# Decoder step: convolution block, MLPs and windowed attention with key-value caches

A Trainium2 kernel in Tile, and a series of changes to it. Each change is traced through the code, then its result is given.

The kernel takes 320 token columns (256 of a sequence and 64 new ones) through a convolution block, an MLP, an attention block and a second MLP. Each dense weight product is three matmuls in `mm3`, over high and low parts that `split` and `split_in` make on the Scalar and Vector engines. In the attention block every step is added to `todo` with a position, the list is sorted by position, and `Stream.run` emits it in that order; the `post` of a step with matmuls is emitted after the next step that has matmuls, and weight halves are split three ahead. The keys and values of the widest cache go through `spread` in pieces: `fetch` loads a slot on `sp`, `mult` scales it on `pool`, and `total` reduces it on `dve`. Waits between engines are generated from the accesses in the order in which they are emitted, and tiles of one tag share `bufs` slots.

## The inputs

The reference program's inputs, by name, type and shape:

~~~text
x_prompt: float32 [1, 256, 2048]
x_sample: float32 [8, 8, 2048]
state_conv: float32 [1, 8, 30, 2048]
cache_kv_w128: float32 [1, 8, 128, 2, 8, 128]
cache_kv_w512: float32 [1, 8, 512, 2, 8, 128]
cache_kv_w2048: float32 [1, 8, 2048, 2, 8, 128]
norm_mix: float32 [2, 2048]
norm_mlp: float32 [2, 2048]
norm_final: float32 [2048]
conv_w_pw1: float32 [1, 2048, 4096]
conv_b_pw1: float32 [1, 4096]
conv_w_dw: float32 [1, 31, 2048]
conv_b_dw: float32 [1, 2048]
conv_ln_g: float32 [1, 2048]
conv_ln_b: float32 [1, 2048]
conv_w_pw2: float32 [1, 2048, 2048]
conv_b_pw2: float32 [1, 2048]
attn_w_qkv: float32 [1, 2048, 9216]
attn_w_o: float32 [1, 1024, 2048]
mlp_w1: float32 [2, 2048, 8192]
mlp_w2: float32 [2, 8192, 2048]
~~~

## The kernel

This version passes the check below. Parts that the changes do not touch are left out, as marked.

~~~python
from contextlib import ExitStack
import concourse.bass as bass
import concourse.tile as tile
from concourse import library_config
from concourse import mybir
from concourse._compat import with_exitstack
import concourse._compat as _compat
def _warn_once_fixed(msg, *args, **kwargs):
    kwargs.pop("level", None)
    pass
_compat.warn_once_per_call_stack = _warn_once_fixed
_compat.log.warn_once_per_call_stack = _warn_once_fixed
try:
    import concourse.bass as _b
    _b.log.warn_once_per_call_stack = _warn_once_fixed
except Exception:
    pass
F32 = mybir.dt.float32
F32R = mybir.dt.float32r
BF = mybir.dt.bfloat16
AF = mybir.ActivationFunctionType
OP = mybir.AluOpType
AX = mybir.AxisListType
D = 2048
KB = D // 128
SEQ = 256
NB = 8
NS = 8
T = SEQ + NB * NS
H = 8
G = 3
CW = 31
HALO = CW - 1
SEG = HALO + 8
NSEG = T // 8
RMS_EPS = 1e-6
LN_EPS = 1e-5
NEG = -1e30
SCALE = 128 ** -0.5
WINDOWS = (128, 512, 2048)
DILATIONS = (1, 4, 16)
QKV_ORDER = ((0, 2), (2, 0), (2, 1), (2, 2), (1, 0), (1, 1), (1, 2), (0, 0), (0, 1))
NKEY = 768
NPE = 640
NNEW = 192
HA = 6
PE_FIRST = 2
V_MIX = (0, 16)
V_MLP = (32, 48)
V_FIN = 64
V_BPW1 = 80
V_BDW = 112
V_LNG = 128
V_LNB = 144
V_BPW2 = 160
V_N = 176
C_ID = 0
C_I2 = 128
C_SEL = 192
C_MN = 200
C_N = C_MN + NNEW
B_ID = 0
B_MS = 128
B_MP = B_MS + NPE
B_N = B_MP + 1152
CV_TAPS = {14: (11, 12), 15: (11, 12)}
@with_exitstack
def decoder_step(ctx: ExitStack, tc: tile.TileContext, I, O):
    nc = tc.nc
    pe, act, dve, pool, sp = nc.tensor, nc.scalar, nc.vector, nc.gpsimd, nc.sync
    consts = ctx.enter_context(tc.tile_pool(name="consts", bufs=1))
    rings = ctx.enter_context(tc.tile_pool(name="rings", bufs=3))
    small = ctx.enter_context(tc.tile_pool(name="small", bufs=2))
    big = ctx.enter_context(tc.tile_pool(name="big", bufs=1))
    tmps = [tc.tile_pool(name="tmp", bufs=2)]
    tmp = tmps[0].__enter__()
    psum = ctx.enter_context(tc.tile_pool(name="psum", bufs=3, space=bass.MemoryType.PSUM))
    x = consts.tile([128, KB, T], F32, name="x")
    vecs = consts.tile([128, V_N], F32, name="vecs")
    act.dma_start(vecs[:, :V_BPW1], I["vecs"][:, :V_BPW1])
    pool.load_library(library_config.all_libraries[10])
    ones = consts.tile([128, 128], F32, name="ones")
    pool.memset(ones, 1.0)
    cst = consts.tile([128, C_N], F32, name="cst")
    ident = cst[:, C_ID:C_ID + 128]
    i2 = cst[:, C_I2:C_I2 + 64]
    sel = cst[:, C_SEL:C_SEL + 8]
    def vec(o):
        return vecs[:, o:o + 1]
    def mm_tile():
        return psum.tile([128, 512], F32, name="mm", bufs=3)
    def s_tile():
        return psum.tile([128, 512], F32, name="s", bufs=3)
    def o_tile():
        return psum.tile([128, 1024], F32, name="o", bufs=1)
    def load(src, units=16):
        raw = rings.tile([128, 2048], F32, name="raw", bufs=4)
        sp.dma_start(raw[:, :units * 128], src)
        return raw
    def split(raw, u0, units):
        n = units * 128
        wh = rings.tile([128, 1024], F32R, name="wh", bufs=4)
        wl = rings.tile([128, 1024], F32R, name="wl", bufs=4)
        r = raw[:, u0 * 128:u0 * 128 + n]
        act.activation(wh[:, :n], r, AF.Copy)
        dve.tensor_sub(wl[:, :n], r, wh[:, :n])
        return wh, wl
    class Chunk:
        def __init__(self, src, units=16):
            self.raw, self.units, self.parts = load(src, units), units, {}
        def part(self, p):
            if p not in self.parts:
                self.parts[p] = split(self.raw, 8 * p, min(8, self.units - 8 * p))
            return self.parts[p]
        def __getitem__(self, u):
            wh, wl = self.part(u // 8)
            c = (u % 8) * 128
            return wh[:, c:c + 128], wl[:, c:c + 128]
    def mm3(ps, w, xh, xl, start, stop):
        wh, wl = w
        pe.matmul(ps, wh, xh, start=start, stop=False)
        pe.matmul(ps, wh, xl, start=False, stop=False)
        pe.matmul(ps, wl, xh, start=False, stop=stop)
    def split_in(hi, lo, src, scale=None):
        if scale is None:
            act.activation(hi, src, AF.Copy)
            dve.tensor_sub(lo, src, hi)
        else:
            act.activation(hi, src, AF.Copy, scale=scale)
            dve.scalar_tensor_tensor(lo, src, scale, hi, op0=OP.mult, op1=OP.subtract)
    tiny = consts.tile([128, 2], F32, name="tiny")
    def rsqrt(out, v, after=None, temps=None):
        if after is not None:
            act.activation(tiny[:, 0:1], after, AF.Sqrt)
        s, y = temps or (tmp.tile([128, T], F32, name="q", bufs=2) for _ in range(2))
        act.activation(s, v, AF.Sqrt)
        if after is not None:
            act.activation(tiny[:, 1:2], s[:, :1], AF.Sigmoid)
        dve.reciprocal(y, s)
        dve.tensor_mul(s, y, y)
        dve.scalar_tensor_tensor(s, s, -0.5, v, op0=OP.mult, op1=OP.mult)
        dve.scalar_tensor_tensor(out, s, 1.5, y, op0=OP.add, op1=OP.mult)
    def tokens(acc, n, eps):
        ps = s_tile()
        rs = small.tile([128, 4, 4], F32, name="rs", bufs=1)
        v, y, u, w = (rs[:, i, :3] for i in range(4))
        dve.memset(rs, 1.0)
        for i in range(3):
            m = min(128, T - 128 * i)
            pe.matmul(ps[:m, i:i + 1], acc[:, 128 * i:128 * i + m], ones[:, :1], start=True, stop=True)
        dve.tensor_scalar(rs[:, 0, :2], ps[:, :2], 1.0 / n, eps, op0=OP.mult, op1=OP.add)
        dve.tensor_scalar(rs[:64, 0, 2:3], ps[:64, 2:3], 1.0 / n, eps, op0=OP.mult, op1=OP.add)
        act.activation(u, v, AF.Sqrt)
        dve.reciprocal(y, u)
        dve.tensor_mul(u, y, y)
        dve.scalar_tensor_tensor(w, u, -0.5, v, op0=OP.mult, op1=OP.mult)
        dve.scalar_tensor_tensor(u, w, 1.5, y, op0=OP.add, op1=OP.mult)
        dg = tmp.tile([128, T], F32, name="q", bufs=2)
        for i in range(3):
            m = min(128, T - 128 * i)
            dve.tensor_scalar(dg[:m, 128 * i:128 * i + m], ident[:m, :m], u[:m, i:i + 1], None, op0=OP.mult)
        pr = s_tile()
        for i in range(3):
            m = min(128, T - 128 * i)
            pe.matmul(pr[:, 128 * i:128 * i + m], ones[:m], dg[:m, 128 * i:128 * i + m], start=True, stop=True)
        return pr[:, :T]
    class Norm:
        def __init__(self, gain):
            self.gain = gain
            self.acc = small.tile([128, T], F32, name="acc", bufs=1)
            self.n = 0
        def add(self, kb, sq=None, eng=dve):
            if self.n == 0:
                act.activation(self.acc, x[:, kb], AF.Square)
            else:
                if sq is None:
                    sq = tmp.tile([128, T], F32, name="sq", bufs=2)
                act.activation(sq, x[:, kb], AF.Square)
                eng.tensor_add(self.acc, self.acc, sq)
            self.n += 1
        def split(self, kb, hi, lo):
            split_in(hi[:, kb], lo[:, kb], x[:, kb], vec(self.gain + kb))
        def finish(self, temps=None):
            ps = s_tile()
            pe.matmul(ps[:, :T], ones, self.acc, start=True, stop=True)
            v, *rest = temps or [tmp.tile([128, T], F32, name="sg", bufs=2)]
            dve.tensor_scalar(v, ps[:, :T], 1.0 / D, RMS_EPS, op0=OP.mult, op1=OP.add)
            self.r = small.tile([128, T], F32, name="r", bufs=1)
            rsqrt(self.r, v, temps=rest)
    def weave(a, b):
        i = j = 0
        while i < len(a) or j < len(b):
            if j * len(a) <= i * len(b) and j < len(b) or i == len(a):
                b[j]()
                j += 1
            else:
                a[i]()
                i += 1
    if True:
        xh = big.tile([128, KB, T], F32R, name="bh")
        xl = big.tile([128, KB, T], F32R, name="bl")
        ah = big.tile([128, KB, T], F32R, name="ah")
        al = big.tile([128, KB, T], F32R, name="al")
# ... lines 204 to 222 left out
        with tc.tile_pool(name="conv", bufs=1) as conv:
            w1 = {j: Chunk(I["pw1"][2 + j]) for j in (1, 0)}
            wdw = conv.tile([128, KB * CW], F32, name="wdw")
            sp.dma_start(wdw, I["wdw"])
            sts = {}
            def state(f):
                q = f // 4
                if q not in sts:
                    sts[q] = conv.tile([128, 4, NB * HALO], F32, name="st", bufs=2)
                    sp.dma_start(sts[q], I["st"][:, 4 * q:4 * q + 4])
                return sts[q][:, f % 4].rearrange("p (b r) -> p b r", b=NB)
            state(0)
            r0 = small.tile([128, T], F32, name="r", bufs=1)
            act.activation(r0, pr, AF.Copy)
            for kb in range(KB):
                t = conv.tile([128, T], F32, name="pacc", bufs=4)
# ... lines 239 to 241 left out
            d = big.tile([128, KB, T], F32, name="bh")
            stats = o_tile()
            gates = []
            negm = conv.tile([128, T], F32, name="negm")
            wbuf = big.tile([128, 3, NSEG, SEG], F32, name="bl")
            def glu_steps(f):
                box = {}
                def half(j, k):
                    def go():
                        if f == 0:
                            if k == 0:
                                box[j] = conv.tile([128, T], F32, name="pacc", bufs=4)
# ... lines 254 to 264 left out
                def gate():
                    box["s"] = sg = tmp.tile([128, T], F32, name="sg", bufs=2)
                    gates.append(sg)
                    act.activation(sg, box[1], AF.Sigmoid, bias=vec(V_BPW1 + KB + f))
                def rest():
                    gl = conv.tile([128, HALO + T], F32, name="gl", bufs=2)
# ... lines 271 to 285 left out
            def dw(f, k):
                return wdw[:, f * CW + k:f * CW + k + 1]
            def seg(a):
                return a.rearrange("p (a b) -> p a b", b=8)
            def tap_steps(fs):
# ... lines 291 to 293 left out
                def win(f, k):
                    return wbuf[:, f % 3, :, k:k + 8]
                def begin():
                    for f in fs:
                        box[f] = s_tile()
                        box["p", f] = pa = conv.tile([128, T], F32, name="pacc", bufs=4)
                        act.activation(seg(pa), win(f, k_pool), AF.Identity, scale=dw(f, k_pool), bias=vec(V_BDW + f))
                        if n_pe:
                            box["pe"] = mm_tile()
                            pe_taps(0, PE_FIRST)
                def pe_taps(a, b):
                    for i in range(a, min(b, n_pe)):
                        f, = fs
                        dg = conv.tile([128, 128], F32, name="dg", bufs=8)
                        act.activation(dg, ident, AF.Copy, scale=dw(f, n_dve + i))
                        pe.matmul(seg(box["pe"][:, :T]), dg, win(f, n_dve + i), start=(i == 0), stop=(i == n_pe - 1))
                def pool_taps(i):
                    n = CW - k_pool - 1
                    for k in range(k_pool + 1 + n * i // n_dve, k_pool + 1 + n * (i + 1) // n_dve):
                        for f in fs:
                            pa = box["p", f]
                            pr_ = conv.tile([128, T], F32, name="prod", bufs=4)
                            act.activation(seg(pr_), win(f, k), AF.Copy, scale=dw(f, k))
                            pool.tensor_add(pa, pa, pr_)
                def tap(k):
                    def go():
                        n = max(0, n_pe - PE_FIRST)
                        pool_taps(k)
                        pe_taps(PE_FIRST + n * k // n_dve, PE_FIRST + n * (k + 1) // n_dve)
                        for f in fs:
                            a = seg(box[f][:, :T])
                            if k:
                                dve.scalar_tensor_tensor(a, win(f, k), dw(f, k), a, op0=OP.mult, op1=OP.add)
                            elif f < 2:
                                dve.tensor_scalar(a, win(f, k), dw(f, k), None, op0=OP.mult)
                            else:
                                dve.scalar_tensor_tensor(a, win(f, k), dw(f, k), seg(negm), op0=OP.mult, op1=OP.add)
                    return go
                def end():
                    for f in fs:
# ... lines 334 to 342 left out
                        sq = tmp.tile([128, T], F32, name="sq", bufs=2)
# ... lines 344 to 353 left out
        e1 = small.tile([128, T], F32, name="acc", bufs=1)
        v = tmp.tile([128, T], F32, name="sg", bufs=2)
        t = tmp.tile([128, T], F32, name="sq", bufs=2)
# ... lines 357 to 360 left out
        rstd = small.tile([128, T], F32, name="r", bufs=1)
        rsqrt(rstd, v, gates[-1][:, :1])
        dve.tensor_mul(e1, e1, rstd)
        tb = big.tile([128, KB, T], F32, name="bl")
        ps4 = [mm_tile()[:, :T] for _ in range(3)] + [s_tile()[:, :T]]
        def pw2a(q):
            if q < 0:
                return
            w = Chunk(I["pw2a"][q])
            for j in range(4):
                kt = 4 * q + j
                for ob in range(4):
                    mm3(ps4[ob], w[4 * j + ob], ah[:, kt], al[:, kt], kt == 0, kt == KB - 1)
        for kb in range(KB):
# ... lines 375 to 377 left out
            sg = tmp.tile([128, T], F32, name=("sg", "q", "sq")[kb % 3], bufs=2)
# ... lines 379 to 384 left out
        bh = big.tile([128, KB, T], F32R, name="bh")
        bl = big.tile([128, KB, T], F32R, name="bl")
        norm = Norm(V_MLP[0])
        def pw2_out(ob, ps):
            dve.scalar_tensor_tensor(x[:, ob], ps, vec(V_BPW2 + ob), x[:, ob], op0=OP.add, op1=OP.add)
            norm.split(ob, bh, bl)
            norm.add(ob)
# ... lines 392 to 400 left out
    def product(src, hi, lo):
        w = Chunk(src)
        ps = mm_tile()[:, :T]
        for kt in range(KB):
            mm3(ps, w[kt], hi[:, kt], lo[:, kt], kt == 0, kt == KB - 1)
        return ps
    def four(src, ps4, hi, lo, norm):
        for q in range(4):
            w = Chunk(src[q])
            for j in range(4):
                kt = 4 * q + j
                if kt == KB - 1:
                    norm.finish()
                for ob in range(4):
                    mm3(ps4[ob], w[4 * j + ob], hi[:, kt], lo[:, kt], kt == 0, kt == KB - 1)
    def mlp(layer, norm, done):
        hh = big.tile([128, KB, T], F32R, name="ah")
        hl = big.tile([128, KB, T], F32R, name="al")
        for hc in range(4):
            ps4 = []
            for ob in range(KB):
# ... lines 422 to 430 left out
                t = tmp.tile([128, T], F32, name="sg", bufs=2)
                q = tmp.tile([128, T], F32, name="q", bufs=2)
# ... lines 433 to 441 left out
    def done0(ob):
        nxt.split(ob, bh, bl)
        nxt.add(ob)
    mlp(0, norm, done0)
    norm = nxt
    tmps[0].__exit__(None, None, None)
    tmp = None
    with tc.tile_pool(name="attn", bufs=1) as ap:
        oo = big.tile([128, 2, H, T], F32R, name="ah")
        oh, ol = oo[:, 0], oo[:, 1]
        zz = ap.tile([128, 2 * 1024 + 5 * 128], F32R, name="zz")
        qpad = zz[:, :2048].rearrange("p (g b c) -> p g b c", g=2, b=NB)
# ... lines 454 to 456 left out
        spread = big.tile([128, 5, 1024], F32, name="al")
        cb = ap.tile([128, B_N], BF, name="cb")
        pool.dma_start(cb, I["cb"])
        idb = cb[:, B_ID:B_ID + 128]
        B = {}
        def diag(g, c):
            z = zz[:, g * 1024 + c:g * 1024 + c + 1]
            return bass.AP(tensor=z.tensor, offset=z.offset, ap=[list(z.ap[0]), [136, 8], [1, 8]])
        class Stream:
            AHEAD = 3
            def __init__(self):
                self.todo, self.later = [], []
            def add(self, pe_, post=None, chunk=None, part=0):
                self.todo.append((pe_, post, chunk, part))
            def run(self):
                halves = []
                for _, _, c, p in self.todo:
                    if c is not None and (c, p) not in halves:
                        halves.append((c, p))
                order = []
                for c, _ in halves:
                    if c not in order:
                        order.append(c)
                nload = nsplit = 0
                def loads(upto):
                    nonlocal nload
                    while nload < min(upto, len(order)):
                        order[nload].load()
                        nload += 1
                for pe_, post, c, p in self.todo:
                    need = halves.index((c, p)) if c is not None else nsplit - 1 - self.AHEAD
                    while nsplit < min(need + 1 + self.AHEAD, len(halves)):
                        k, q = halves[nsplit]
                        loads(order.index(k) + 1)
                        k.part(q)
                        loads(order.index(k) + (5 if q == k.parts_n - 1 else 4))
                        nsplit += 1
                    if pe_ is None:
                        post()
                        continue
                    pe_()
                    last, self.later = self.later, ([post] if post is not None else [])
                    for f in last:
                        f()
                for f in self.later:
                    f()
        class Late:
            def __init__(self, src, units=16):
                self.src, self.units, self.parts, self.raw = src, units, {}, None
                self.parts_n = -(-units // 8)
            def load(self):
                self.raw = load(self.src, self.units)
            def part(self, p):
                if p not in self.parts:
                    self.parts[p] = split(self.raw, 8 * p, min(8, self.units - 8 * p))
                return self.parts[p]
            def __getitem__(self, u):
                wh, wl = self.part(u // 8)
                c = (u % 8) * 128
                return wh[:, c:c + 128], wl[:, c:c + 128]
        def softmax_tail(S, src, m, rows):
            l = small.tile([128, 1], F32, name="l")
            act.activation(S, src, AF.Exp, bias=m[:rows], accum_out=l[:rows])
            dve.reciprocal(l[:rows], l[:rows])
            act.activation(S, S, AF.Copy, scale=l[:rows])
        todo = []
        def add(pos, pe_, post=None, chunk=None, part=0):
            todo.append((pos, len(todo), (pe_, post, chunk, part)))
        E2 = {}
        slots = [0]
        def piece(kind, h, b, at):
            n = slots[0]
            slots[0] += 1
            t = spread[:, n % 4]
            def fetch():
                sp.dma_start(t, I[kind + "2"][h, b])
            def mult():
                wide = spread[:, 4]
                pool.partition_broadcast(wide, E2[kind, h, b // 4][32 * (b % 4):32 * (b % 4) + 1, :])
                pool.tensor_mul(t, t, wide)
            def total():
                if b == 0:
                    E2["sum", kind, h] = ap.tile([128, NB * NS], F32, name="t" + kind, bufs=2)
                dve.tensor_reduce(E2["sum", kind, h][:, 8 * b:8 * b + 8], t.rearrange("p (a c) -> p a c", a=8),
                                  axis=AX.X, op=OP.add)
            add(at - 2.9, None, fetch)
            add(at, None, mult)
            add(at + 4.5, None, total)
        def row(kind, h, half, src):
            r = E2[kind, h, half] = ap.tile([128, 1024], F32, name="R", bufs=2)
            for j in range(4):
                b = 4 * half + j
                sp.dma_start(r[32 * j:32 * j + 1, :], src[8 * b:8 * b + 8, :])
        def scores2(h, t0):
            def go():
                E2["qT", h] = ps = s_tile()
                pe.transpose(ps[:64, :128], B[h, 0, 2][:, SEQ:], ident)
            def post():
                q = ap.tile([64, 128], F32, name="qT")
                act.activation(q, E2["qT", h][:64, :128], AF.Copy)
                E2["q", h] = q
                row("k", h, 0, q)
            add(t0 + 6, go, post)
            add(t0 + 12, None, lambda: row("k", h, 1, E2["q", h]))
            for b in range(NB):
                piece("k", h, b, t0 + 9 + 2.2 * b)
        def side(h, t0):
            E = {}
            def step(pos, pe_, post=None, chunk=None, part=0):
                add(t0 + pos, pe_, post, chunk, part)
            def v_t(pos, g):
                def go():
                    if g == 0:
                        E["vn"] = ap.tile([128, 3, 3, 128], F32, name="vn")
                    v = B[h, 2, g]
                    E["vt", g] = ps = s_tile()
                    for kb in range(2):
                        pe.transpose(ps[:, kb * 128:kb * 128 + 128], v[:, kb * 128:kb * 128 + 128], ident)
                    pe.transpose(ps[:64, 256:384], v[:, SEQ:], ident)
                def post():
                    ps, vn = E["vt", g], E["vn"]
                    act.activation(vn[:, g, 0:2], ps[:, :256].rearrange("p (a b) -> p a b", a=2), AF.Copy)
                    act.activation(vn[:64, g, 2], ps[:64, 256:384], AF.Copy)
                step(pos, go, post)
            def q_fill():
                for g in range(2):
                    q = B[h, 0, g][:, SEQ:].rearrange("p (b s) -> p b s", b=NB)
                    act.activation(diag(g, 0), q, AF.Copy)
                    dve.tensor_sub(diag(g, 64), q, diag(g, 0))
            def new_s(pos):
                def go():
                    E["new"] = ps = s_tile()
                    for g in range(G):
                        pe.matmul(ps[:64, g * 64:g * 64 + 64], B[h, 0, g][:, SEQ:], B[h, 1, g][:, SEQ:], start=True,
                                  stop=True)
                def post():
                    E["S"] = S = ap.tile([64, NKEY + NNEW], F32, name="S")
                    E["m"] = small.tile([64, 8], F32, name="m")
                    dve.tensor_add(S[:, NKEY:], E["new"][:64, :NNEW], cst[:64, C_MN:C_MN + NNEW])
                    dve.tensor_reduce(E["m"][:, 0:1], S[:, NKEY:], axis=AX.X, op=OP.max)
                step(pos, go, post)
            def scores2_in(pos):
                def go():
                    E["s2"] = ps = s_tile()
                    pe.transpose(ps[:64, :128], E2["sum", "k", h], ident)
                def post():
                    act.activation(E["S"][:, NPE:NKEY], E["s2"][:64, :128], AF.Copy)
                    dve.tensor_reduce(E["m"][:, 3:4], E["s2"][:64, :128], axis=AX.X, op=OP.max)
                step(pos, go, post)
            def p_s(pos, i):
                n = 128 * (i + 1)
                off = B_MP + (0 if i == 0 else 384)
                gss = ((0, 1, 2),) if i == 0 else ((0, 1), (2,))
                def go():
                    E["ps", i] = both = o_tile() if i else s_tile()
                    for gs in gss:
                        c, w = gs[0] * n, len(gs) * n
                        pe.matmul(both[:, c:c + w], idb, cb[:, off + c:off + c + w], start=True, stop=False)
                        for g in gs:
                            pe.matmul(both[:, g * n:g * n + n], B[h, 0, g][:, i * 128:i * 128 + 128],
                                      B[h, 1, g][:, :n], start=False, stop=(g == gs[-1]))
                def post():
                    if i == 0:
                        sp_ = ap.tile([128, 1536], F32, name="Sp")
                        E["Sp"], E["ptp"] = sp_[:, :768], sp_[:, 768:].rearrange("p (a b) -> p a b", b=128)
                    m = small.tile([128, 1], F32, name="mx")
                    dve.tensor_reduce(m, E["ps", i][:, :3 * n], axis=AX.X, op=OP.max, negate=True)
                    softmax_tail(E["Sp"][:, :3 * n], E["ps", i][:, :3 * n], m, 128)
                step(pos, go, post)
            def p_t(pos, i, c0):
                def go():
                    E["pt", i, c0] = ps = s_tile()
                    for c in range(3):
                        pe.transpose(ps[:, c * 128:c * 128 + 128], E["Sp"][:, (c0 + c) * 128:(c0 + c + 1) * 128], ident)
                def post():
                    act.activation(E["ptp"][:, c0:c0 + 3], E["pt", i, c0][:, :384].rearrange("p (a b) -> p a b", a=3), AF.Copy)
                step(pos, go, post)
            def p_o(pos, i):
                n = i + 1
                def go():
                    E["po"] = ps = s_tile()
                    for c in range(3 * n):
                        g, kb = divmod(c, n)
                        pe.matmul(ps[:, :128], E["vn"][:, g, kb], E["ptp"][:, c], start=(c == 0), stop=(c == 3 * n - 1))
                def post():
                    cs = slice(i * 128, i * 128 + 128)
                    split_in(oh[:, h, cs], ol[:, h, cs], E["po"][:, :128])
                step(pos, go, post)
            C0 = {0: (0, 512), 2: (512, 128)}
            def qk(k, *pos):
                c = Late(I["k0"][h], 8) if k == 2 else Late(I["k1"][h, k])
                first, last = k in C0, k in (1, 2)
                c0, n = C0[k if first else 0]
                g = (1, 1, 0)[k]
                nb = 8 if k == 2 else 2
                def half(p):
                    b0 = 0 if k == 2 else (0 if first else 4) + 2 * p
                    done = last and (k == 2 or p == 1)
                    def go():
                        if first and p == 0:
                            E["qk"] = ps = s_tile()
                            pe.matmul(ps[:, :n], idb, cb[:, B_MS + c0:B_MS + c0 + n], start=True, stop=False)
                        ps = E["qk"]
                        wh, wl = c.part(p)
                        for j in range(nb):
                            pe.matmul(ps[:, :n], qpad[:, g, b0 + j], wh[:, j * n:j * n + n], start=False, stop=False)
                            pe.matmul(ps[:, :n], qpad[:, g, b0 + j], wl[:, j * n:j * n + n], start=False,
                                      stop=(done and j == nb - 1))
                        if done:
                            E["out", k] = ps
                    def post():
                        ps, S = E["out", k], E["S"]
                        act.activation(S[:, c0:c0 + n], ps[:64, :n], AF.Copy)
                        dve.tensor_add(S[:, c0:c0 + n], ps[64:128, :n], S[:, c0:c0 + n])
                        dve.tensor_reduce(E["m"][:, k:k + 1], S[:, c0:c0 + n], axis=AX.X, op=OP.max)
                    step(pos[p], go, post if done else None, c, p)
                for p in range(c.parts_n):
                    half(p)
            def s_soft():
                n = small.tile([64, 1], F32, name="mn")
                dve.tensor_reduce(n, E["m"][:, 0:4], axis=AX.X, op=OP.max, negate=True)
                softmax_tail(E["S"], E["S"], n, 64)
            def s_t(pos, t0, n):
                def go():
                    E["st", t0] = ps = s_tile()
                    for t in range(n):
                        c = (t0 + t) * 128
                        pe.transpose(ps[:, t * 64:t * 64 + 64], E["S"][:, c:c + 128], ident[:64, :64])
                def post():
                    pv = E["st", t0][:, :n * 64].rearrange("p (t c) -> p t c", t=n)
                    act.activation(pt[:, t0:t0 + n, 0:64], pv, AF.Copy)
                    dve.tensor_sub(pt[:, t0:t0 + n, 64:128], pv, pt[:, t0:t0 + n, 0:64])
                step(pos, go, post)
            def n_t(pos):
                def go():
                    E["nt"] = ps = s_tile()
                    for g in range(G):
                        c = NKEY + g * 64
                        pe.transpose(ps[:64, g * 64:g * 64 + 64], E["S"][:, c:c + 64], ident[:64, :64])
                def post():
                    E["pn"] = pn = ap.tile([64, NNEW], F32, name="pn")
                    act.activation(pn, E["nt"][:64, :NNEW], AF.Copy)
                step(pos, go, post)
            def pv(pos, t):
                if t % 2 == 0:
                    E["v", t // 2] = Late(I["v"][h, t // 2]) if t < 4 else Late(I["v0"][h], 8)
                c = E["v", t // 2]
                def go():
                    if t == 0:
                        E["o"] = o_tile()
                    for wi, w in enumerate(c.part(t % 2)):
                        for a in range(2):
                            pe.matmul(E["o"][:, a * 512:a * 512 + 512], pt[:, t], w[:, a * 512:a * 512 + 512],
                                      start=(t == 0 and wi == 0), stop=(t == 4 and wi == 1))
                step(pos, go, None, c, t % 2)
            def s_red():
                om = ap.tile([128, NB, 128], F32, name="Sp")
                E["orr"] = ap.tile([128, 128], F32, name="orr")
                dve.tensor_tensor(om, E["o"].rearrange("p (b d) -> p b d", b=NB),
                                  sel[:, :, None].to_broadcast([128, NB, 128]), op=OP.mult)
                dve.tensor_reduce(E["orr"], om.rearrange("p b d -> p d b"), axis=AX.X, op=OP.add)
            def s_out(pos):
                def go():
                    E["so"] = ps = s_tile()
                    pe.matmul(ps[:, :64], E["orr"], i2, start=True, stop=False)
                    for g in range(G):
                        pe.matmul(ps[:, :64], E["vn"][:64, g, 2], E["pn"][:, g * 64:g * 64 + 64], start=False,
                                  stop=(g == G - 1))
                def post():
                    E["os"] = ap.tile([128, 64], F32, name="os")
                    dve.tensor_copy(E["os"], E["so"][:, :64])
                    if last:
                        s_end()
                step(pos, go, post)
            def s_end():
                dve.tensor_add(E["os"], E["os"], E2["sum", "v", h])
                split_in(oh[:, h, SEQ:], ol[:, h, SEQ:], E["os"])
            last = h == H - 1
            for g in range(G):
                v_t(.3 * g, g)
            step(1.2, None, q_fill)
            new_s(2.4)
            scores2_in(2.7)
            p_s(3, 0)
            qk(0, 3.2, 4.2)
            qk(1, 5.2, 6.2)
            p_t(6.4, 0, 0)
            qk(2, 7.2)
            p_o(8.6, 0)
            p_s(9.2, 1)
            step(9.8, None, s_soft)
            p_t(13.6, 1, 0)
            p_t(13.9, 1, 3)
            s_t(14.6, 0, 5)
            n_t(14.9)
            p_o(17, 1)
            t2, dt = (13.5, 2.1) if last else (26.6, 2.2)
            step(11.5 if last else 22, None, lambda: row("v", h, 0, E["S"][:, NPE:NKEY]))
            step(11.5 if last else 30, None, lambda: row("v", h, 1, E["S"][:, NPE:NKEY]))
            for b in range(NB):
                piece("v", h, b, t0 + t2 + dt * b)
            for t in range(5):
                pv(18 + 2.2 * t, t)
            step(28.3, None, s_red)
            s_out(33.2)
            if not last:
                step(48.5, None, s_end)
        def qkv_steps(h):
            L = []
            for j in range(9):
                c = Late(I["qkv"][h, j])
                box = {}
                def quarter(q, c=c, j=j, box=box):
                    def go():
                        if q == 0:
                            box["ps"] = mm_tile()[:, :T]
                        for kt in range(4 * q, 4 * q + 4):
                            mm3(box["ps"], c[kt], bh[:, kt], bl[:, kt], kt == 0, kt == KB - 1)
                    def post():
                        r, g = QKV_ORDER[j]
                        ps = box["ps"]
                        if h == 0 and j == 0:
                            w3 = ap.tile([128, 3, T], F32, name="Sp")
                            norm.finish([w3[:, i] for i in range(3)])
                        t = ap.tile([128, T], F32, name=f"{'qkv'[r]}{g}", bufs=2 if j == 0 else 1)
                        if r == 0:
                            dve.scalar_tensor_tensor(t, ps, SCALE, norm.r, op0=OP.mult, op1=OP.mult)
                        else:
                            dve.tensor_mul(t, ps, norm.r)
                            sp.dma_start(O["kv"][h, r - 1, g], t)
                        B[h, r, g] = t
                    L.append((go, post if q == 3 else None, c, q // 2))
                for q in range(4):
                    quarter(q)
            return L
        def wo_steps():
            L = []
            for j in range(8):
                c = Late(I["woa"][j], 2 * HA)
                for a in range(2):
                    for q in range(2):
                        def go(j=j, a=a, c=c, q=q):
                            if q == 0:
                                B["wo", j, a] = mm_tile()[:, :T]
                            for k in range(4 * q, min(4 * q + 4, HA)):
                                mm3(B["wo", j, a], c[a * HA + k], oh[:, k], ol[:, k], k == 0, k == HA - 1)
                        def post(j=j, a=a):
                            ob = 2 * j + a
                            dve.tensor_add(x[:, ob], x[:, ob], B["wo", j, a])
                        L.append((go, post if q else None, c, (a * HA + min(4 * q + 3, HA - 1)) // 8))
            return L
        norm2 = Norm(V_MLP[1])
        with tc.manual_schedule():
            for h in range(H + 1):
                for i, st in enumerate(qkv_steps(h) if h < H else wo_steps()):
                    add(36 * h + (i if h < H else 1 if i == 0 else 3.5 + .92 * (i - 1)), *st)
                if h < H:
                    scores2(h, 36 * h)
                if h:
                    side(h - 1, 36 * h)
            S = Stream()
            for _, _, st in sorted(todo, key=lambda e: e[:2]):
                S.add(*st)
            S.run()
        for ob in range(KB):
            if ob % 8 == 0:
                w = Chunk(I["wob"][ob // 8])
            ps = mm_tile()[:, :T]
            for k in range(HA, H):
                mm3(ps, w[2 * (ob % 8) + k - HA], oh[:, k], ol[:, k], k == HA, k == H - 1)
            dve.tensor_add(x[:, ob], x[:, ob], ps)
            norm2.split(ob, bh, bl)
            norm2.add(ob, ap.tile([128, T], F32, name=f"k{ob % 3}"), pool)
        norm = norm2
    nxt = Norm(V_FIN)
    tmp = ctx.enter_context(tc.tile_pool(name="tmp2", bufs=2))
    fin = []
    def done1(ob):
        if ob == 0:
            fin.append(big.tile([128, KB, T], F32, name="bh"))
        xg = fin[0]
        nxt.add(ob)
        act.activation(xg[:, ob], x[:, ob], AF.Copy, scale=vec(V_FIN + ob))
    mlp(1, norm, done1)
    pr = tokens(nxt.acc, D, RMS_EPS)
    xg = fin[0]
    r1 = small.tile([128, T], F32, name="r", bufs=1)
    act.activation(r1, pr, AF.Copy)
    for q in range(8):
        s2 = slice(2 * q, 2 * q + 2)
        (pool if q in (3, 6) else dve).tensor_tensor(xg[:, s2], xg[:, s2], r1[:, None, :].to_broadcast([128, 2, T]),
                                                     op=OP.mult)
        (act if q % 2 else sp).dma_start(O["y"][:, s2], xg[:, s2])
def _masks():
# ... lines 851 to 857 left out
    mn = np.full((64, G, 64), NEG, np.float32)
    ms = np.full((128, NPE), NEG, np.float32)
    ms[64:] = 0
    mp = np.full((2, 128, G, 256), NEG, np.float32)
# ... lines 862 to 877 left out
    cb[:, B_ID:B_ID + 128] = np.eye(128)
    cb[:, B_MS:B_MS + NPE] = ms
    cb[:, B_MP:B_MP + 384] = mp[0][:, :, :128].reshape(128, 384)
    cb[:, B_MP + 384:] = mp[1].reshape(128, 768)
    return cst, cb.astype(ml_dtypes.bfloat16)
def _layout(i):
    import numpy as np
    c = np.ascontiguousarray
    def cols(v):
        return v.reshape(-1, 128).T
    def tiles(w):
        k, n = w.shape
        return w.reshape(k // 128, 128, n // 128, 128).transpose(2, 1, 0, 3)
# ... lines 891 to 907 left out
        a[f"w1_{n}"] = c(w1.reshape(64, 128, 2048))
        if n == 1:
            a["w1a_1"] = c(w1[:4].reshape(4, 128, 4, 4, 128).transpose(2, 1, 3, 0, 4).reshape(4, 128, 2048))
        a[f"w2_{n}"] = c(i["mlp_w2"][n].reshape(4, KB, 128, KB, 128).transpose(0, 3, 2, 1, 4).reshape(4, KB, 128, 2048))
    w = i["attn_w_qkv"][0].reshape(KB, 128, G, 3, H, 128)
    a["qkv"] = c(w.transpose(4, 2, 3, 1, 0, 5)[:, [g for _, g in QKV_ORDER], [r for r, _ in QKV_ORDER]]
                 .reshape(H, 9, 128, 2048))
    w = i["attn_w_o"][0].reshape(H, 128, KB, 128)
    a["woa"] = c(w[:HA].reshape(HA, 128, 8, 2, 128).transpose(2, 1, 3, 0, 4).reshape(8, 128, 2 * HA * 128))
    a["wob"] = c(w[HA:].reshape(2, 128, 2, 8, 128).transpose(2, 1, 3, 0, 4).reshape(2, 128, 2048))
    k0 = i["cache_kv_w128"][0][:, :, 0]
    a["k0"] = c(k0.transpose(2, 3, 0, 1).reshape(H, 128, 1024))
    k1 = i["cache_kv_w512"][0][:, :, 0].reshape(2, 4, 512, H, 128)
    a["k1"] = c(k1.transpose(3, 0, 4, 1, 2).reshape(H, 2, 128, 2048))
    c2 = i["cache_kv_w2048"][0].reshape(NB, 128, 16, 2, H, 128)[:, :, :NS]
    a["k2"] = c(c2[:, :, :, 0].transpose(3, 0, 1, 2, 4).reshape(H, NB, 128, 1024))
    a["v2"] = c(c2[:, :, :, 1].transpose(3, 0, 4, 2, 1).reshape(H, NB, 128, 1024))
    v1 = i["cache_kv_w512"][0][:, :, 1].reshape(NB, 4, 128, H, 128).transpose(3, 1, 2, 0, 4)
    v0 = i["cache_kv_w128"][0][:, :, 1].reshape(NB, 1, 128, H, 128).transpose(3, 1, 2, 0, 4)
# ... lines 927 to 930 left out
_OUT = {"y": (128, KB, T), "cp": (128, KB, HALO), "cs": (128, KB, NB * HALO), "kv": (H, 2, G, 128, T)}
def kernel(**inputs):
# ... lines 933 to 937 left out
    I = {k: nc.dram_tensor(k, v.shape, mybir.dt.from_np(v.dtype), kind="ExternalInput").ap() for k, v in arrays.items()}
    O = {k: nc.dram_tensor("out_" + k, s, F32, kind="ExternalOutput").ap() for k, s in _OUT.items()}
# ... lines 940 to 948 left out
    for g in range(G):
        keep = min(WINDOWS[g], SEQ)
        out.append(c(kv[g, SEQ - keep:SEQ].reshape(1, 1, keep, 2, H, 128)))
        out.append(c(kv[g, SEQ:].reshape(1, NB, NS, 2, H, 128)))
    return tuple(out)
~~~

## The check

Each version is built for the chip and then run in the instruction-level simulator with its race detector on. The run must end, and the outputs must be finite and agree with the reference within bounds. A version can fail by a data race (a PSUM bank conflict among them), a semaphore race, a deadlock, NaN or inf, wrong values, a read of memory that it has not written, or a refusal by the build. The simulator fills memory that was never written with NaN and refuses most reads of bytes that still belong to an earlier tile. Tile gives a tile its slot at its first write; tiles of one tag take their slots in the order in which the code first writes them, while other ready work may be reordered; a deadlock over slots is found when the kernel is built.

## Change 1, to the kernel above

~~~diff
--- before.py
+++ after.py
@@ -43,7 +43,7 @@
 NKEY = 768
 NPE = 640
 NNEW = 192
-HA = 6
+HA = 7
 PE_FIRST = 2
 V_MIX = (0, 16)
 V_MLP = (32, 48)
@@ -818,12 +818,10 @@
             for _, _, st in sorted(todo, key=lambda e: e[:2]):
                 S.add(*st)
             S.run()
+        w = Chunk(I["wob"])
         for ob in range(KB):
-            if ob % 8 == 0:
-                w = Chunk(I["wob"][ob // 8])
             ps = mm_tile()[:, :T]
-            for k in range(HA, H):
-                mm3(ps, w[2 * (ob % 8) + k - HA], oh[:, k], ol[:, k], k == HA, k == H - 1)
+            mm3(ps, w[ob], oh[:, HA], ol[:, HA], True, True)
             dve.tensor_add(x[:, ob], x[:, ob], ps)
             norm2.split(ob, bh, bl)
             norm2.add(ob, ap.tile([128, T], F32, name=f"k{ob % 3}"), pool)
@@ -914,7 +912,7 @@
                  .reshape(H, 9, 128, 2048))
     w = i["attn_w_o"][0].reshape(H, 128, KB, 128)
     a["woa"] = c(w[:HA].reshape(HA, 128, 8, 2, 128).transpose(2, 1, 3, 0, 4).reshape(8, 128, 2 * HA * 128))
-    a["wob"] = c(w[HA:].reshape(2, 128, 2, 8, 128).transpose(2, 1, 3, 0, 4).reshape(2, 128, 2048))
+    a["wob"] = c(w[HA].reshape(128, 2048))
     k0 = i["cache_kv_w128"][0][:, :, 0]
     a["k0"] = c(k0.transpose(2, 3, 0, 1).reshape(H, 128, 1024))
     k1 = i["cache_kv_w512"][0][:, :, 0].reshape(2, 4, 512, H, 128)
~~~

The change moves head 6 of the output projection from the final `wob` loop into `wo_steps`, leaving `wob` as one 16-unit chunk for head 7. Two things are to be checked: whether `w[ob]` picks from the re-laid `wob` the block for output `ob`, and whether every column of `oh[:, 6]` and `ol[:, 6]` is written before the `wo_steps` matmuls that read it.

`w[HA]` has the shape (128, 16, 128), so `c(w[HA].reshape(128, 2048))` puts output block `ob` at column `ob * 128`. `Chunk(I["wob"])` has 16 units, and `w[ob]` takes part `ob // 8` at column `(ob % 8) * 128`, the same 128 columns. The layout fits.

Head 6 is built by `side(6, 252)`. Its `last` is false, so `step(48.5, None, s_end)` stands at 300.5, and only `s_end` writes `oh[:, 6, SEQ:]` and `ol[:, 6, SEQ:]`. The `wo_steps` are placed from 36 * 8 = 288, the first of them at 289. Step 1 (`j` 0, `a` 0, `q` 1) stands at 288 + 3.5 = 291.5 and, with `HA` at 7, multiplies by `k` 4, 5 and 6 over all 320 columns.

The matmul is therefore emitted before the write, and nothing makes it wait. `oo` takes the single `ah` slot that `hh` of `mlp` held, so columns 256 to 319 of head 6 are still that tile's bytes, and the read is refused. A chip would multiply by old MLP data.

Verdict: it reads memory that it has not written, or goes out of bounds.

Result: the version read memory that it had not written, or went out of bounds.

~~~text
RuntimeError: Attempt to read data for sbuf tensor ah_12622 (id: 1387) accessed memory that's potentially conflicting with
  - ah_4526 (line 417, id: 598)
~~~

## Change 2, to the kernel above

~~~diff
--- before.py
+++ after.py
@@ -533,7 +533,8 @@
             def mult():
                 wide = spread[:, 4]
                 pool.partition_broadcast(wide, E2[kind, h, b // 4][32 * (b % 4):32 * (b % 4) + 1, :])
-                pool.tensor_mul(t, t, wide)
+                for c in (0, 512):
+                    pool.tensor_mul(t[:, c:c + 512], t[:, c:c + 512], wide[:, c:c + 512])
             def total():
                 if b == 0:
                     E2["sum", kind, h] = ap.tile([128, NB * NS], F32, name="t" + kind, bufs=2)
~~~

The change splits the product in `mult` into two `pool.tensor_mul` calls, each over 512 of the 1024 columns. Two things are to be checked: whether the two slices together cover every column of `t` that `total` reduces, and whether the next `partition_broadcast` into `spread[:, 4]` is ordered after both products have read `wide`.

`t` is `spread[:, n % 4]`, 1024 columns wide. The loop takes `c` as 0 and 512, so the products write columns 0 to 511 and 512 to 1023, each from the same columns of `t` and `wide`. `total` views `t` as 8 groups of 128 columns: groups 0 to 3 lie in the first product and groups 4 to 7 in the second. Both calls are in the step at `at`, and `total` is emitted at `at + 4.5`, so its read depends on both writes.

`wide` is the one region `spread[:, 4]`, and the broadcasts and products all run on `pool`. The Trainium skill's GPSIMD page says that consecutive Pool instructions are no barrier between the Q7 cores, so queue order alone does not settle it. Each product is recorded as a reader of `wide`, and the next `mult` emits its `partition_broadcast` after both. That write is tracked against two readers where there was one, and each product is tracked against its own broadcast. No position in `todo` moves and each element gets the same product, so the sums are unchanged.

Verdict: it passes the check.

Result: the version passed the check.

## Change 3, to the kernel above

~~~diff
--- before.py
+++ after.py
@@ -734,33 +734,33 @@
             last = h == H - 1
             for g in range(G):
                 v_t(.3 * g, g)
-            step(1.2, None, q_fill)
-            new_s(2.4)
-            scores2_in(2.7)
-            p_s(3, 0)
-            qk(0, 3.2, 4.2)
-            qk(1, 5.2, 6.2)
-            p_t(6.4, 0, 0)
-            qk(2, 7.2)
-            p_o(8.6, 0)
-            p_s(9.2, 1)
-            step(9.8, None, s_soft)
-            p_t(13.6, 1, 0)
-            p_t(13.9, 1, 3)
-            s_t(14.6, 0, 5)
-            n_t(14.9)
-            p_o(17, 1)
-            t2, dt = (13.5, 2.1) if last else (26.6, 2.2)
-            step(11.5 if last else 22, None, lambda: row("v", h, 0, E["S"][:, NPE:NKEY]))
-            step(11.5 if last else 30, None, lambda: row("v", h, 1, E["S"][:, NPE:NKEY]))
+            step(.9, None, q_fill)
+            new_s(1)
+            scores2_in(1.3)
+            p_s(1.6, 0)
+            qk(0, 2.5, 3.5)
+            qk(1, 4.6, 5.6)
+            p_t(5, 0, 0)
+            qk(2, 6.6)
+            p_o(7.2, 0)
+            p_s(8.2, 1)
+            step(8.8, None, s_soft)
+            p_t(12.3, 1, 0)
+            p_t(12.6, 1, 3)
+            s_t(13, 0, 5)
+            n_t(13.3)
+            p_o(15.5, 1)
+            t2 = 12.2 if last else 22.4
+            step(t2 - 3, None, lambda: row("v", h, 0, E["S"][:, NPE:NKEY]))
+            step(t2 - 3 if last else t2 - .5, None, lambda: row("v", h, 1, E["S"][:, NPE:NKEY]))
             for b in range(NB):
-                piece("v", h, b, t0 + t2 + dt * b)
+                piece("v", h, b, t0 + t2 + (2 if last else 1.75) * b)
             for t in range(5):
-                pv(18 + 2.2 * t, t)
-            step(28.3, None, s_red)
-            s_out(33.2)
+                pv(17 + 2.2 * t, t)
+            step(28, None, s_red)
+            s_out(31.5)
             if not last:
-                step(48.5, None, s_end)
+                step(38.8, None, s_end)
         def qkv_steps(h):
             L = []
             for j in range(9):
~~~

The change moves most steps of `side` to earlier positions and starts the value pieces sooner, at closer spacing. Two things are to be checked: whether each `fetch` into a `spread` slot comes after the `total` of the piece that last used that slot, and whether each value `row` can take its `R` slot given where the key pieces' `mult` steps last read it.

Pieces are numbered in batches of 8, so piece `b` uses slot `b % 4`. Relative to 36 * `h`, key piece 4 has its `mult` at 17.8 and its `total` at 22.3, while value piece 0 of the head before has its `fetch` at 22.4 - 2.9 = 19.5 into the same slot. That `total` sums raw value data. Those bytes are written, so the fault would show only when outputs are compared.

The first value `row`, at 19.4, follows the last `mult` on the first key row, at 15.6. The second, at 21.9, waits for the key `mult` at 24.4. The fetches that Pool needs until then, at 19.3, 19.5, 21.25 and 21.5, precede it on `sp`, so the slot comes free.

`step(38.8, None, s_end)` reads all 64 columns of `E2["sum", "v", h]`. Each `total` writes 8 of them, and piece 7 has its own at 22.4 + 12.25 + 4.5 = 39.15. Columns 56 to 63 are read unwritten, already for head 0, which ends the run before any comparison.

Verdict: it reads memory that it has not written, or goes out of bounds.

Result: the version read memory that it had not written, or went out of bounds.

~~~text
RuntimeError: Attempt to read data for sbuf tensor tv_13974 (id: 1547) accessed memory that's partially uninitialized
~~~

## Change 4, to the kernel above

~~~diff
--- before.py
+++ after.py
@@ -541,7 +541,7 @@
                                   axis=AX.X, op=OP.add)
             add(at - 2.9, None, fetch)
             add(at, None, mult)
-            add(at + 4.5, None, total)
+            add(at + 4, None, total)
         def row(kind, h, half, src):
             r = E2[kind, h, half] = ap.tile([128, 1024], F32, name="R", bufs=2)
             for j in range(4):
@@ -554,12 +554,11 @@
             def post():
                 q = ap.tile([64, 128], F32, name="qT")
                 act.activation(q, E2["qT", h][:64, :128], AF.Copy)
-                E2["q", h] = q
-                row("k", h, 0, q)
+                for half in range(2):
+                    row("k", h, half, q)
             add(t0 + 6, go, post)
-            add(t0 + 12, None, lambda: row("k", h, 1, E2["q", h]))
             for b in range(NB):
-                piece("k", h, b, t0 + 9 + 2.2 * b)
+                piece("k", h, b, t0 + 8.2 + 1.75 * b)
         def side(h, t0):
             E = {}
             def step(pos, pe_, post=None, chunk=None, part=0):
~~~

The change issues both key rows in one `post`, starts the key pieces earlier at closer spacing, and moves every `total` half a position earlier. Two things are to be checked: whether each piece's `total` precedes the `fetch` that next fills its `spread` slot, and whether the second key row takes its `R` slot only after the previous value pieces' last `mult` has read it.

Piece `b` uses slot `b % 4`, so a slot returns after four pieces. Key pieces now stand 1.75 apart: the next `fetch` is at `at` + 7 - 2.9 = `at` + 4.1, and `total` is at `at + 4`. Value pieces of every head but the last, at 26.6 + 2.2 * `b`, fetch from 23.7, 25.9, 28.1 and 30.3, after the key totals at 19.2, 20.95, 22.7 and 24.45. Their own last totals, at 39.4, 41.6, 43.8 and 46.0, precede the next window's key fetches at 41.3, 43.05, 44.8 and 46.55. Every `total` comes first; the last head's fetches, from 13.5 - 2.9 = 10.6, follow the same 46.0, which is 10.0 in that head's window. The 46.0 also precedes `s_end` at 48.5.

`R` has two slots, and the second key row reuses the one of the second value row. That row's last `mult` is value piece 7 at 26.6 + 15.4 = 42.0, emitted at once because its `pe_` is `None`. The transpose stands at 36 + 6 = 42, but its `post` waits for the next matmul step, the second half of `qk(1, 5.2, 6.2)` at 42.2. Both rows are thus emitted after that `mult` and before the first key `mult` at 44.2.

Verdict: it passes the check.

Result: the version passed the check.
